# Adaptive-norm layer with convolution, sparse attention and a Strassen-style feed-forward block

A Trainium2 kernel in Tile, and a series of changes to it. Each change is traced through the code, then its result is given.

The kernel processes 512 tokens of width 2048 and splits most matmul operands into a high and a low part, so that `mm3` forms each product with three matmuls accumulated in PSUM. An `Order` object records the instructions issued through it with their read and write extents, plans a timetable across the engines, and emits the instructions in planned order, holding each first write of tag "m" until one of the NMAIN slots has been given. The projection phase interleaves the `w_kv` and `w_cv` steps with a generator, `work`, which streams modulation weights through `ring`, normalizes tokens and prepares their split forms. Attention uses tiles of attc, and attc and stage belong to `front`. After `front.close()` a last `Order` runs the rest of the output projection and the feed-forward part from ffp and mainp tiles, with DRAM tiles holding intermediate results.

## The inputs

The reference program's inputs, by name, type and shape:

~~~text
x: float32 [1, 512, 2048]
c: float32 [1, 2048]
w_ada: float32 [1, 2048, 12288]
b_ada: float32 [1, 12288]
norm1_g: float32 [1, 2048]
w_in: float32 [1, 2048, 5656]
conv_w: float32 [1, 3, 1024]
conv_b: float32 [1, 1024]
cmp_pe_k: float32 [1, 32, 128]
cmp_pe_v: float32 [1, 32, 128]
cmp_w1_k: float32 [1, 4096, 256]
cmp_w2_k: float32 [1, 256, 128]
cmp_w1_v: float32 [1, 4096, 256]
cmp_w2_v: float32 [1, 256, 128]
gnorm_conv_g: float32 [1, 1024]
gnorm_attn_g: float32 [1, 1024]
w_out: float32 [1, 2048, 2048]
norm2_g: float32 [1, 2048]
w_ff1: float32 [1, 2048, 8192]
w_ff2: float32 [1, 8192, 2048]
normf_g: float32 [2048]
~~~

## The kernel

This version passes the check below. Parts that the changes do not touch are left out, as marked.

~~~python
import math
from itertools import cycle
from contextlib import ExitStack
import concourse.bass as bass
import concourse.tile as tile
from concourse import mybir
from concourse._compat import with_exitstack
F32 = mybir.dt.float32
F32R = mybir.dt.float32r
BF16 = mybir.dt.bfloat16
AF = mybir.ActivationFunctionType
OP = mybir.AluOpType
AX = mybir.AxisListType
P = 128
T = 512
D = 2048
NK = D // P
HD = 128
NG = 2
NR = 4
NQ = T // P
NCMP = (T - 32) // 16 + 1
EPS = 1e-6
NEG = -1e30
BIG = 3e38
SCALE = HD ** -0.5
BLOB = 1088
SLOT = 1024
WIDE = 1088
SHIFT = 16
VEC_W = 336 + 88
CST_W = 1281 - 1152 + 80
NMAIN = 29
NSIDE = 7
NWA = 8
NBANK = 6
NCV = 7
NU = 6
SLACK = 1.0
SOON = 10.0
STAND = 10.0
LATER = 1.3
BURST = 1.0
SPARE = 2.0
TABLE = 1.28
ROOM = 1.0
EARLIER = 30.0
NGATE = 10
KEEP = 0.0
V_BADA, V_N1, V_CW, V_CB, V_GC, V_GA, V_N2, V_NF, V_C, V_ID, V_END = \
    0, 96, 112, 136, 144, 152, 160, 176, 192, 208, 336
C_COS, C_SIN, C_MASK, C_CMASK, C_ROW, C_END = 0, 512, 1024, 1152, 1280, 1281
M_SH1, M_SC1, M_G1, M_SH2, M_SC2, M_G2 = range(6)
class Order:
    RATE, RUSH = 340e3, 365e3
    class Node:
        __slots__ = ("i", "eng", "call", "cost", "lag", "size", "preds", "succs", "late", "loose", "born",
                     "begin", "ready", "left", "lane", "slack", "due")
    def __init__(self, tc, tag, count, passes=1, pace=0.000456, rush=0.0, rate=RATE):
        self.tc, self.tag, self.count, self.passes = tc, tag, count, passes
        self.lane, self.kept, self.slack, self.wide, self.pace = 0, set(), 0.0, (0.11, 0.00182), pace
        self.rush, self.rate = rush, rate
        self.nodes, self.past, self.seen, self.rings = [], {}, {}, {}
        self.outer, self.loose, self.due, self.extra = set(), False, 0.0, 0.0
        for e in ("tensor", "vector", "scalar", "sync", "gpsimd"):
            setattr(self, e, Order.Engine(self, e, getattr(tc.nc, e)))
    class Engine:
        def __init__(self, order, name, real):
            self.order, self.name, self.real = order, name, real
        def __getattr__(self, op):
            def record(*args, **kw):
                self.order.record(self.name, op, getattr(self.real, op), args, kw)
            return record
# ... lines 74 to 96 left out
    def meet(x, y):
        return any(a <= d and c <= b for a, b in x for c, d in y)
    @staticmethod
    def within(x, y):
        return all(any(c <= a and b <= d for c, d in y) for a, b in x)
    @staticmethod
    def width(ap):
        n = 1
        for _, c in list(ap.ap)[1:]:
            n *= c
        return n
# ... lines 108 to 135 left out
    def record(self, eng, op, real, args, kw):
# ... lines 137 to 150 left out
        for ap in outs + ins:
# ... lines 152 to 154 left out
            if name not in self.seen:
                self.seen[name] = []
                self.past[name] = []
                if ap.space != bass.MemoryType.DRAM and ap.tensor.tag == self.tag and name in read:
                    self.outer.add(name)
                elif ap.space != bass.MemoryType.DRAM and name not in read and name not in self.outer:
                    tag, bufs = ap.tensor.tag, ap.tensor.tag_meta.bufs
                    if tag == self.tag:
# ... lines 163 to 169 left out
        for ap in ins:
            name, at = Order.extent(ap)
            if name in self.past:
                x.preds.update(i for i, w, to in self.past[name] if w and Order.meet(at, to))
        for ap in outs:
            name, at = Order.extent(ap)
            x.preds.update(i for i, w, to in self.past[name] if Order.meet(at, to))
            self.past[name] = [h for h in self.past[name] if not Order.within(h[2], at)]
            self.past[name].append((x.i, True, at))
        for ap in ins:
            name, at = Order.extent(ap)
            if name in self.past:
                self.past[name].append((x.i, False, at))
# ... lines 183 to 186 left out
    def keep(self, tile):
        self.kept.add(tile.name)
    def emit(self):
        nodes = self.nodes
        t, ideal, fixed, best = 0.0, {}, None, None
        for x in nodes:
# ... lines 193 to 195 left out
            for i in x.preds:
                nodes[i].succs.append(x.i)
        for n in range(self.passes):
            total, out = self.plan(ideal, t, fixed)
            if best is None or total < best[0]:
                best = total, [(x.begin, x.i) for x in out]
            ideal = {x.i: x.begin for x in nodes if x.eng == "tensor" and not x.loose}
            if n % 4 == 3:
                end = total
                for i in sorted(ideal, key=lambda i: -ideal[i]):
                    end -= nodes[i].cost
                    ideal[i] = min(ideal[i], end)
            t = total
            fixed = sorted(ideal, key=lambda i: (ideal[i], i)) if n % 2 == 0 else None
# ... lines 210 to 213 left out
        for _, i in sorted(best[1]):
            ins = self.tc.keep_in_program_order(nodes[i].call())
            if nodes[i].born:
                if prev is not None:
                    self.tc.add_manual_dep(
# ... lines 219 to 222 left out
    def plan(self, ideal, t, fixed):
# ... lines 224 to 231 left out
        for x in reversed(nodes):
            move = x.cost + x.lag if not x.size else 2.5 + x.size / Order.RATE
            x.late = min([nodes[s].late - (move if nodes[s].eng != x.eng or x.eng not in ("tensor", "vector") else x.cost)
                          for s in x.succs] + [ideal.get(x.i, t + 10.0 - x.due)])
        free = dict.fromkeys(("tensor", "vector", "scalar", "sync", "gpsimd"), 0.0)
        wire = 0.0
        ready = {e: [] for e in free}
        lanes = {}
# ... lines 240 to 252 left out
        while len(out) < len(nodes):
            best = None
            for e in free:
# ... lines 256 to 259 left out
                for x, k, q in c:
                    at = max(free[e], x.ready + x.slack, wire - 2.0 if x.size else 0.0)
                    if x.born:
                        last = max(rank[n] for n in x.born)
                        if last >= len(given):
                            continue
                        at = max(at, given[last])
                    key = (at, k, x.late, x.i)
                    if best is None or key < best[0]:
                        best = key, x, q
            (at, *_), x, q = best
            e = x.eng
            if q is not None:
                q.pop()
            else:
                ready[e].remove(x)
            x.begin = at
            free[e] = at + x.cost
            end = at + x.cost + x.lag
            if x.size:
                wire = max(wire, at + 1.5)
                wire += x.size / (Order.RUSH if wire < self.rush else self.rate)
                end = wire + (2.2 if wire < self.rush else 2.3 if e == "gpsimd" else 0.7)
            for n in ends.get(x.i, ()):
                users[n] -= 1
                if not users[n] and (n in rank or n in self.outer) and n not in self.kept:
                    if len(given) < len(mine):
                        given.append(max([end] + given[-1:]))
            for s in x.succs:
                y = nodes[s]
                y.left -= 1
                y.ready = max(y.ready, free[e] if e == y.eng and e in ("tensor", "vector") else end)
                if not y.left and (y.eng != "tensor" or y.loose):
                    ready[y.eng].append(y)
            out.append(x)
        return max(free.values()), out
@with_exitstack
def hybrid_layer(ctx: ExitStack, tc: tile.TileContext, a, out):
    nc = tc.nc
    PSUM = bass.MemoryType.PSUM
    consts = ctx.enter_context(tc.tile_pool(name="consts", bufs=1))
    small = ctx.enter_context(tc.tile_pool(name="small", bufs=4))
    mainp = ctx.enter_context(tc.tile_pool(name="mainp", bufs=NMAIN))
    dram = ctx.enter_context(tc.tile_pool(name="dram", bufs=1, space=bass.MemoryType.DRAM))
    front = ExitStack()
    attc = front.enter_context(tc.tile_pool(name="attc", bufs=1))
    stage = front.enter_context(tc.tile_pool(name="stage", bufs=2))
    def slot(dtype=F32, name="m"):
        return mainp.tile([P, SLOT], dtype, name=name, tag="m")
    def pair(dtype=F32, name="m"):
        return slot(dtype, name)[:, :2 * T].rearrange("p (a b) -> p a b", a=2)
    proj = ExitStack()
    psp = proj.enter_context(tc.tile_pool(name="psp", bufs=8, space=PSUM))
    banks = cycle([psp.tile([P, T], F32, name="ps") for _ in range(8)])
    def bank():
        return next(banks)
    vec = consts.tile([P, VEC_W], F32, name="vec")[:, :V_END]
    eps = consts.tile([P, 1], F32, name="eps")
    ones = consts.tile([P, P], F32, name="ones")
    junk = small.tile([P, 1], F32, name="junk", bufs=1)
    fill = bank()
    def filler(engine, by=None):
        by = ones[:, None, :].to_broadcast([P, NQ, P]) if by is None else by
        cols = fill if len(by.shape) == 3 else fill[:, :by.shape[-1]]
        return engine.matmul(cols, ones, by, start=True, stop=True)
    tc.keep_in_program_order(nc.vector.memset(ones, 1.0))
    tc.keep_in_program_order(nc.vector.memset(eps, EPS))
    tc.keep_in_program_order(nc.scalar.activation(junk, eps, AF.Tanh))
    for _ in range(2):
        tc.keep_in_program_order(filler(nc.tensor))
    xs = [pair(name="x2") for _ in range(NK // 2)]
    nc = order = Order(tc, xs[0].tensor.tag, NMAIN, passes=16, pace=0.000444, rush=40.0, rate=325e3)
    order.wide = (0.225, 0.00178)
    ts = [small.tile([P, T], F32, name="t", tag="t", bufs=5) for _ in range(5)]
    scr, temps = ts[0].bitcast(BF16), cycle(ts[1:])
    accums = cycle([small.tile([P, T], F32, name="sacc", tag="acc2k", bufs=2) for _ in range(2)])
    kslc = [attc.tile([P, 2, 32 + T], F32R, name=f"kslc{g}") for g in range(NG)]
    vcmp = attc.tile([P, NG, 2, P], F32R, name="vcmp")
    causal = attc.tile([P, T], F32, name="causal")
    whl = [stage.tile([P, 2 * WIDE], F32R, name="wh") for _ in range(2)]
    whl = cycle([[t[:, :BLOB], t[:, WIDE:WIDE + BLOB]] for t in whl])
    wraw = cycle([stage.tile([P, WIDE], F32, name="raw", bufs=3)[:, :BLOB] for _ in range(3)])
    accs = cycle([small.tile([P, 2], F32, name="acc") for _ in range(4)])
    def temp(shape=(P, T), dtype=F32, name=None):
        t = next(temps)[:, :math.prod(shape[1:])].bitcast(dtype)
        if len(shape) == 4:
            return t.rearrange("p (a b c) -> p a b c", b=shape[2], c=shape[3])
        return t if len(shape) == 2 else t.rearrange("p (a b) -> p a b", b=shape[2])
    def accum(name=None):
        return next(accums)
    class lane:
        def __init__(self, n):
            self.n = n
        def __enter__(self):
            self.n, order.lane = order.lane, self.n
        def __exit__(self, *_):
            order.lane = self.n
    class wanted:
        def __enter__(self):
            order.due = SOON
        def __exit__(self, *_):
            order.due = 0.0
    class floating:
        def __enter__(self):
            order.loose = True
        def __exit__(self, *_):
            order.loose = False
# ... lines 367 to 379 left out
    def split(dst, src):
        nc.scalar.activation(dst[:, 0], src, AF.Copy)
        nc.vector.tensor_tensor(out=dst[:, 1], in0=src, in1=dst[:, 0].bitcast(F32), op=OP.subtract)
    def mm3(ps, lh, ll, rh, rl, start, stop, more=False):
        nc.tensor.matmul(ps, lh, rh, start=start, stop=False, skip_group_check=more)
        nc.tensor.matmul(ps, lh, rl, start=False, stop=False, skip_group_check=more)
        nc.tensor.matmul(ps, ll, rh, start=False, stop=stop, skip_group_check=more)
# ... lines 387 to 392 left out
    cst = attc.tile([P, CST_W], F32, name="cst")[:, :C_END - C_CMASK]
# ... lines 394 to 397 left out
    mod = consts.tile([P, 96], F32, name="mod")
    aff = consts.tile([P, 2 * NK], F32, name="aff")
    cs = [pair(name="cs") for _ in range(2)]
    csd = [dram.tile([P, 2, T], F32, name=f"csd{i}") for i in range(2)]
    half = small.tile([P, 72], F32, name="half", bufs=1)[:, :NK]
    nc.scalar.activation(half, vec[:, V_C:V_ID], AF.Tanh, scale=0.5)
    nc.vector.tensor_scalar(half, half, 1.0, 0.5, op0=OP.add, op1=OP.mult)
    sc = small.tile([P, NK], F32, name="sc", bufs=1)
    nc.vector.tensor_tensor(out=sc, in0=half, in1=vec[:, V_C:V_ID], op=OP.mult)
    nc.scalar.activation(junk, half[:, 0:1], AF.Sqrt)
    first_b = small.tile([P, NK], F32, name="bg", bufs=1)
    nc.vector.scalar_tensor_tensor(out=first_b, in0=vec[:, V_BADA + M_SC1 * NK:V_BADA + M_SC1 * NK + NK], scalar=1.0,
                                   in1=vec[:, V_N1:V_N1 + NK], op0=OP.add, op1=OP.mult)
    part_done = set()
    turn = [2]
    def dot(w, i, acc):
        nc.vector.scalar_tensor_tensor(out=scr, in0=w, scalar=1.0, in1=cs[i].rearrange("p a b -> p (a b)"),
                                       op0=OP.mult, op1=OP.mult, accum_out=acc[i])
    late = attc.tile([P, 3, 2, NK], F32, name="late")
    LATE = {M_G1: 0, M_SC2: 1, M_SH2: 2}
    counted = dict.fromkeys(LATE, 0)
    def halves_of(n):
        which, k = divmod(n, NK)
        if which == M_G2:
            return [mod[:, m:m + 1] for m in (n, M_SC1 * NK + k)]
        if which not in LATE:
            acc = next(accs)
            return [acc[:, i:i + 1] for i in range(2)]
        return [late[:, LATE[which], i, k:k + 1] for i in range(2)]
    def bias_in(n, acc):
        which, k = divmod(n, NK)
        if which == M_G2:
            return
        if which in LATE:
# ... lines 432 to 434 left out
            c = slice(which * NK, which * NK + NK)
            v = late[:, LATE[which]]
            nc.vector.tensor_tensor(out=mod[:, c], in0=v[:, 0], in1=v[:, 1], op=OP.add)
            nc.vector.tensor_tensor(out=mod[:, c], in0=mod[:, c], in1=vec[:, V_BADA + c.start:V_BADA + c.stop],
# ... lines 439 to 448 left out
    def ada_steps(n):
        acc = halves_of(n)
        for i in range(2):
            w = ring[turn[0] % (4 if 0 in part_done else NWA)]
            turn[0] += 1
            order.slack = SLACK if n // NK not in (M_SC1, M_SH1) else 0.0
            nc.sync.dma_start(out=w, in_=a["w_ada"][2 * n + i])
            order.slack = 0.0
            dot(w, i, acc)
            order.slack = 0.0
            if i:
                bias_in(n, acc)
            yield 1.25
    def col(which, k):
        return mod[:, which * NK + k:which * NK + k + 1]
    def row_norm(bank, square, width, dst, t0=0, t1=NQ, slack=0.0, spread=0.0, table=None):
        total = bank()
        order.slack = slack
        for t in range(t0, t1):
            nc.tensor.matmul(total[:, t:t + 1], square[:, t * P:(t + 1) * P], ones[:, 0:1],
                             start=True, stop=True)
            order.slack = 0.0
        return row_bcast(bank, total[:, t0:t1], width, dst[:, t0 * P:t1 * P], spread, table)
    def row_bcast(bank, total, width, dst, spread=0.0, table=None):
        n = total.shape[-1]
        rs = small.tile([P, NQ], F32, name="rs")[:, :n]
# ... lines 475 to 483 left out
        for t in range(n):
            nc.tensor.matmul(ps[:, t * P:(t + 1) * P], rs[:, t:t + 1].to_broadcast([P, P]), ident,
                             start=True, stop=True)
            order.slack = 0.0
        if dst is not None:
            nc.scalar.activation(dst, ps[:, :n * P], AF.Copy)
        return ps
    def modulate(x, k, which, sh):
        t = temp(name="tmod")[:, :x.shape[-1]]
        nc.scalar.activation(t, x, AF.Identity, scale=aff[:, which * NK + k:which * NK + k + 1],
                                 bias=col(sh, k))
        return t
    def scale_col(which, k, sc, g, n=1):
        nc.vector.scalar_tensor_tensor(out=aff[:, which * NK + k:which * NK + k + n],
                                       in0=mod[:, sc * NK + k:sc * NK + k + n], scalar=1.0,
                                       in1=vec[:, g + k:g + k + n], op0=OP.add, op1=OP.mult)
    side = proj.enter_context(tc.tile_pool(name="side", bufs=NSIDE, reuse_waits="tile"))
    spreads = [bank() for _ in range(4)]
    lead = bank()
    def across(dst, cols, slack=0.0):
        order.slack = slack
        for t in range(cols.shape[-1]):
            nc.tensor.matmul(dst[:, t * P:(t + 1) * P], cols[:, t:t + 1].to_broadcast([P, P]), ident,
                             start=t == 0, stop=True, skip_group_check=True)
            order.slack = 0.0
    for i in range(2):
# ... lines 510 to 516 left out
    across(spreads[2], sc[:, 2 * NQ:3 * NQ])
    nc.tensor.matmul(lead[:, P:P + 1], row, ones[:, 0:1], start=True, stop=True)
    nc.scalar.activation(aff[:, 0:1], lead[:, P:P + 1], AF.Identity, scale=vec[:, V_N1:V_N1 + 1],
                         bias=first_b[:, 0:1])
    across(spreads[3], sc[:, 3 * NQ:])
    for i in range(NQ - 1):
        if i % 2 == 0:
            nc.vector.tensor_copy(cs[i // 2][:, i % 2], spreads[i])
        else:
            nc.scalar.activation(cs[i // 2][:, i % 2], spreads[i], AF.Copy)
    hs, us = [None] * NK, []
    part = {}
# ... lines 529 to 531 left out
    sides = [side.tile([P, 2, T], F32R, name="h") for _ in range(NSIDE)]
    norm, spare = [None], [None]
    def raw_tokens(k):
        if k % 2 == 0:
            nc.sync.dma_start(out=xs[k // 2], in_=a["xt"][k // 2])
        x, u = xs[k // 2][:, k % 2], sides[k]
        if k < 2:
            nc.scalar.activation(u[:, 0], x, AF.Copy, scale=aff[:, k:k + 1])
        if k == 0:
            nc.scalar.activation(cs[1][:, 1], spreads[3], AF.Copy)
            order.nodes[-1].preds.add(len(order.nodes) - 2)
        t = temp(name="tmod")
# ... lines 544 to 548 left out
    def squares(i):
        if 2 * i >= NU:
            nc.sync.dma_start(out=xs[i], in_=a["xt"][i])
        sq = pair(name="sq2")
        nc.scalar.activation(sq, xs[i], AF.Square)
        order.nodes[-1].preds.add(us[min(i + 4, len(us) - 1)])
        if norm[0] is None:
            norm[0] = sq
        else:
            nc.vector.tensor_tensor(out=norm[0], in0=norm[0], in1=sq, op=OP.add)
    def root(st):
        sq = norm[0]
        nc.vector.tensor_tensor(out=sq[:, 0], in0=sq[:, 0], in1=sq[:, 1], op=OP.add)
        with floating():
            order.slack = ROOM
            for t in range(NQ):
                nc.tensor.matmul(st[:, t:t + 1], sq[:, 0, t * P:(t + 1) * P], ones[:, 0:1], start=t == 0, stop=True,
                                 skip_group_check=True)
                order.slack = 0.0
            rs = small.tile([P, NQ], F32, name="rs")
            nc.scalar.activation(rs, st[:, :NQ], AF.Sqrt, scale=1.0 / D, bias=eps)
            nc.vector.reciprocal(rs, rs)
            across(st, rs, ROOM)
        nc.scalar.activation(rb, st, AF.Copy)
    def tokens(k):
        x = xs[k // 2][:, k % 2]
        order.slack = STAND if k > NU + 1 else 0.0
        nc.vector.tensor_tensor(out=x, in0=x, in1=rb, op=OP.mult)
        order.slack = 0.0
        h = sides[k % NSIDE] if NU <= k < NU + NSIDE else pair(F32R, name="h_m")
        t = modulate(x, k, 0, M_SH1)
        nc.scalar.activation(h[:, 0], t, AF.Copy)
        return k, h, t
    def low(k, h, t):
        nc.vector.tensor_tensor(out=h[:, 1], in0=t, in1=h[:, 0].bitcast(F32), op=OP.subtract)
        hs[k] = h
    wb = small.tile([P, 16], F32, name="wb", bufs=1)
    def shifted():
        while spare[0] is None:
            yield 0.1
        st = spare[0]
        br = pair(name="br").rearrange("p a b -> p (a b)")[:, :NU * P]
        for k in range(0, NU, NQ):
            n = min(NQ, NU - k)
            with floating():
                across(st, mod[:, M_SH1 * NK + k:M_SH1 * NK + k + n], SPARE)
            nc.scalar.activation(br[:, k * P:(k + n) * P], st[:, :n * P], AF.Copy)
        for n in range(8 + NCV):
            w = ring[turn[0] % NWA][:, :NU * P]
            turn[0] += 1
            order.slack = SLACK
            nc.sync.dma_start(out=w, in_=a["w_t"][n])
            order.slack = 0.0
            nc.vector.scalar_tensor_tensor(out=scr[:, :NU * P], in0=w, scalar=1.0,
                                           in1=br, op0=OP.mult, op1=OP.mult, accum_out=wb[:, n:n + 1])
            yield 0.15 * NU
        turn[0] += turn[0] % 2
    def biased(grp):
        for n in range((8, NCV)[grp]):
            nc.scalar.activation(part[grp, n], part[grp, n], AF.Identity, bias=wb[:, 8 * grp + n:8 * grp + n + 1])
    def rope(dst, ps):
        t = pair(name="rt")
        nc.vector.tensor_tensor(out=t[:, 0], in0=ps, in1=cos, op=OP.mult)
        yield 0.65
        nc.vector.tensor_tensor(out=t[0:64, 1], in0=ps[64:128], in1=sin[64:128], op=OP.mult)
        yield 0.65
        nc.vector.tensor_tensor(out=t[64:128, 1], in0=ps[0:64], in1=sin[0:64], op=OP.mult)
        yield 0.65
        nc.vector.tensor_tensor(out=dst, in0=t[:, 0], in1=t[:, 1], op=OP.add)
# ... lines 618 to 638 left out
    def work():
        late = None
        for k in range(NU, NK):
            for w in (M_SC1, M_SH1):
                for n, cost in enumerate(ada_steps(w * NK + k)):
                    yield cost
                    if late is not None and n == 0:
                        low(*late)
                        late = None
                        yield 0.7
            late = tokens(k)
            yield 0.9
        low(*late)
        yield 0.7
        for k in range(NU):
            yield from ada_steps(M_SH1 * NK + k)
        yield from shifted()
        for k in range(NU):
            low(*tokens(k))
            yield 1.3
        while todo:
            yield from ada_steps(todo.pop(0))
    BY_PART = (0, 1, 2, 3)
    stretches = [(0, 0, NU), (1, 0, NU), (0, NU, 8), (1, NU, 10), (0, 8, NK), (1, 10, NK)]
    steps = [(("w_kv", "w_cv")[grp], k) for grp, k0, k1 in stretches for k in range(k0, k1)]
    begins = {(grp, k0) for grp, k0, _ in stretches}
    finals = {(grp, k1 - 1) for grp, _, k1 in stretches}
    steps.append(("w_conv", 0))
    def blob(s):
        name, k = steps[s]
        return weights(a[name][k], cols=NCV * P if name == "w_cv" else 1024, fast=s == 0)
    raw_tokens(0)
    w = blob(0)
    for _ in ada_steps(M_SC1 * NK + 1):
        pass
    plain = list(range(NK // 2))
    flow = work()
    clock, ready = 0.0, 0.0
    for s, (name, k) in enumerate(steps[:-1]):
        grp = 0 if name == "w_kv" else 1
        width = (8, NCV)[grp]
        first, last = (grp, k) in begins and k == 0, (grp, k) in finals
        if (grp, k) in begins:
            ps = [bank() for _ in range(width)]
            for n in range(width) if k else ():
                if k == NU:
                    nc.vector.tensor_tensor(out=ps[n], in0=part[grp, n], in1=rb, op=OP.mult)
                elif n % 2:
                    nc.vector.tensor_copy(ps[n], part[grp, n])
                else:
                    nc.scalar.activation(ps[n], part[grp, n], AF.Copy)
            spare[0] = bank() if grp else None
        wh, wl = w
        h = sides[k] if k < NU else hs[k]
        if s in BY_PART:
            for j, (w_, h_) in enumerate(((wh, 0), (wl, 0), (wh, 1))):
                for n in range(width):
                    nc.tensor.matmul(ps[n], w_[:, n * P:(n + 1) * P], h[:, h_], start=first and j == 0,
                                     stop=False, skip_group_check=True)
        for n in range(width) if s not in BY_PART else ():
            c = slice(n * P, (n + 1) * P)
            mm3(ps[n], wh[:, c], wl[:, c], h[:, 0], h[:, 1], first, k == NK - 1, True)
        ready += 0.7 * width
        if s < NU - 1:
            raw_tokens(s + 1)
            w = blob(s + 1)
            if s + 2 < NU:
                for _ in ada_steps(M_SC1 * NK + s + 2):
                    pass
        else:
            w = blob(s + 1)
            clock += 1.2
            nxt = steps[s + 1][1]
            if s == 2 * NU - 2:
                while plain:
                    squares(plain.pop(0))
                root(spare[0])
            while s + 1 >= 2 * NU and hs[nxt] is None and steps[s + 1][0] != "w_conv":
                clock += next(flow)
        if s > 4 and plain:
            squares(plain.pop(0))
        if last:
            for n in range(width):
                if (grp, n) not in part:
                    if n % 2 == 0:
                        pp = pair(name="part")
                    part[grp, n] = pp[:, n % 2]
                nc.scalar.activation(part[grp, n], ps[n], AF.Copy)
        while s >= 2 * NU and clock < ready - 1.0:
            clock += next(flow)
        if s == 14:
            nc.sync.dma_start(out=cst, in_=a["cst"][:, C_CMASK:])
            nc.sync.dma_start(out=causal[:, T - P:], in_=a["cst"][:, C_MASK:C_CMASK])
            nc.sync.dma_start(out=rot, in_=a["cst"][:, C_COS:C_MASK].rearrange("p (a b) -> p a b", a=2))
            nc.vector.memset(causal[:, :T - P], 0.0)
    while hs[NU - 1] is None:
        next(flow)
    for grp in range(2):
        biased(grp)
    for cost in keys():
        pass
    part_done.add(0)
    while turn[0] % 2:
        next(flow)
    for i in range(2):
        order.slack = KEEP
        nc.gpsimd.dma_start(out=csd[i], in_=cs[i])
        order.slack = 0.0
    both = [next(banks) for _ in range(8)]
    banks, others = cycle(both[:NBANK]), cycle(both[NBANK:])
    def other():
        return next(others)
    def more_ada(n):
        for _ in range(min(n, len(todo))):
            m = todo.pop(0)
            acc = halves_of(m)
            for i in range(2):
                w = ring[turn[0] % 4]
                turn[0] += 1
                order.slack = SLACK
                nc.sync.dma_start(out=w, in_=a["w_ada"][2 * m + i])
# ... lines 760 to 765 left out
    def tick():
        if background:
            try:
                with lane(-1):
                    next(background[0])
            except StopIteration:
                background.pop(0)
# ... lines 773 to 802 left out
        def load(blk):
            both = []
            for which in range(2):
                w = slot(name="sw")[:, :1024]
                nc.sync.dma_start(out=w, in_=a["cmp_w1"][which * 8 + blk])
                both.append((w, len(order.nodes) - 1))
            return both
# ... lines 810 to 893 left out
    gates = attc.tile([P, NQ, NG, NR, 3], F32, name="gates")
# ... lines 895 to 922 left out
    def head(n):
        q = pair(F32R, name="q")
        with wanted():
            for _ in rope_split(q, raws[n], SCALE):
                pass
        qs.append(q)
    def mixed(j):
        y = ys[j // 2][:, j % 2]
        nc.vector.scalar_tensor_tensor(out=y, in0=y, scalar=vec[:, V_GC + j:V_GC + j + 1], in1=rc,
                                       op0=OP.mult, op1=OP.mult)
        m = pair(F32R, name="mix")
        with wanted():
            split(m, y)
        mix.append(m)
# ... lines 937 to 973 left out
    pa = att.enter_context(tc.tile_pool(name="pa", bufs=8, reuse_waits="tile"))
    psw = att.enter_context(tc.tile_pool(name="psw", bufs=2, space=PSUM, reuse_waits="tile"))
    pss = att.enter_context(tc.tile_pool(name="pss", bufs=3, space=PSUM, reuse_waits="tile"))
    pst = att.enter_context(tc.tile_pool(name="pst", bufs=2, space=PSUM, reuse_waits="tile"))
    psv = att.enter_context(tc.tile_pool(name="psv", bufs=1, space=PSUM, reuse_waits="tile"))
    ssq = attc.tile([P, NG, NQ], F32, name="ssq")
# ... lines 980 to 983 left out
    pws = cycle([psw.tile([P, T], F32, name="pw") for _ in range(2)])
    scores = cycle([pss.tile([P, T], F32, name="s") for _ in range(3)])
    turned = cycle([pst.tile([P, T], F32, name="pt") for _ in range(2)])
    pvs = cycle([psv.tile([P, T], F32, name="pv")])
    ps_ = cycle([pa.tile([P, T], F32, name="p") for _ in range(8)])
    tts = cycle([pa.tile([P, 2, T], F32R, name="tt", bufs=3) for _ in range(3)])
    pcs = cycle([attc.tile([P, NR + 3, 32], F32, name="pc", bufs=2) for _ in range(2)])
    cols4 = {n: cycle([small.tile([P, NR], F32, name=n) for _ in range(4)]) for n in ("nm", "sm", "cf", "rs")}
# ... lines 992 to 1004 left out
    def attention(g, qb):
        L = (qb + 1) * P
# ... lines 1007 to 1097 left out
    tot = small.tile([P, NQ], F32, name="tot")
# ... lines 1099 to 1138 left out
    front.close()
    nc = order = Order(tc, x1[0].tensor.tag, NMAIN, pace=0.000444)
    order.wide = (0.235, 0.00205)
    ffn = ExitStack()
    ffp = ffn.enter_context(tc.tile_pool(name="ffp", bufs=2, reuse_waits="tile"))
    psf = ffn.enter_context(tc.tile_pool(name="psf", bufs=8, space=PSUM, reuse_waits="tile"))
    HT = T // 2
    rw = cycle([ffp.tile([P, 1024], F32, name="rw", tag=f"rw{i}", bufs=1) for i in range(6)])
    hl = cycle([ffp.tile([P, 2048 + 4 * SHIFT], F32R, name="hl", tag=f"hl{i}", bufs=1) for i in range(3)][::-1])
    class Low:
        def __init__(self, t, at, moved):
            self.t, self.at, self.moved = t, at, moved
        def __getitem__(self, cols):
            a, b = cols[1].start, cols[1].stop
            o = self.at + (SHIFT if self.moved and a >= 7 * P else 0)
            return self.t[:, o + a:o + b]
        def parts(self):
            return [slice(0, 7 * P), slice(7 * P, 8 * P)] if self.moved else [slice(0, 8 * P)]
    place = [0]
    ffp.tile([P, SHIFT], F32, name="shift", bufs=1)
    sg = {t: cycle([ffp.tile([P, 1024], d, name="sg", bufs=2) for _ in range(2)])
          for t, d in (("first", F32R), ("sums", F32), ("last", F32R))}
    gt = cycle([ffp.tile([P, 2, 2, HT], F32R, name="gt", bufs=3) for _ in range(3)])
    gb = cycle([ffp.tile([P, 2, HT], F32R, name="gb", bufs=1)])
    p1s = cycle([ffp.tile([P, HT], F32, name="p1", bufs=3) for _ in range(3)])
    banks = [psf.tile([P, T], F32, name="pf") for _ in range(8)]
    banks = cycle(banks[2:] + banks[:2])
    LO, HI = slice(0, HT), slice(HT, T)
    halves = (LO, HI)
    whole = slice(0, T)
    def bankf():
        return next(banks)
    def raw_blob(src):
        raw = next(rw)
        nc.sync.dma_start(out=raw, in_=src)
        return raw
    def hl_tile(moved=False):
        t, o = next(hl), place[0] * SHIFT
        return t[:, o:o + 1024], Low(t, 1024 + o, moved)
    def hilo(dst, src, minus=False):
        high, low = dst
        nc.scalar.activation(high, src, AF.Copy, scale=-1.0 if minus else 1.0)
        for c in low.parts() if isinstance(low, Low) else [slice(0, 1024)]:
            x, h = src[:, c], high[:, c].bitcast(F32)
            if minus:
                nc.vector.scalar_tensor_tensor(out=low[:, c], in0=x, scalar=-1.0, in1=h,
                                               op0=OP.mult, op1=OP.subtract)
            else:
                nc.vector.tensor_tensor(out=low[:, c], in0=x, in1=h, op=OP.subtract)
        return dst
    def square_into(sacc, xm, c, first):
        if first:
            nc.scalar.activation(sacc[:, c], xm, AF.Square)
        else:
            sq = temp(name="sq")[:, c]
            nc.scalar.activation(sq, xm, AF.Square)
            nc.vector.tensor_tensor(out=sacc[:, c], in0=sacc[:, c], in1=sq, op=OP.add)
    def residual(ps, m, c):
        xm = x1[m // 2][:, m % 2, c]
        nc.vector.scalar_tensor_tensor(out=xm, in0=ps, scalar=col(M_G1, m), in1=xm,
                                       op0=OP.mult, op1=OP.add)
        square_into(sacc, xm, c, m == 0)
    x1d = [dram.tile([P, 2, T], F32, name=f"x1d{i}") for i in range(NK // 2)]
    sacc = accum()
    def gates_left():
        again = [slot(name="cs")[:, :1024] for _ in range(2)]
        for i in range(2):
            nc.sync.dma_start(out=again[i], in_=csd[i].rearrange("p a b -> p (a b)"))
        wide = [slot(name="wa")[:, :1024] for _ in range(4)]
        for k in range(NK - NGATE, NK):
# ... lines 1209 to 1222 left out
    for k in range(8):
        wh, wl = oa[k] if k < 2 else hilo(hl_tile(), raw_blob(a["w_oa"][k]))
        for i in range(8):
            s = slice(i * P, (i + 1) * P)
            mm3(pm[i], wh[:, s], wl[:, s], mixa[k][:, 0], mixa[k][:, 1], k == 0, k == 7)
    for i in range(8):
        residual(pm[i][:, whole], i, whole)
        if i % 2:
            nc.gpsimd.dma_start(out=x1d[i // 2], in_=x1[i // 2])
    place[0] = 1
    kept = []
    for i in range(8):
        if i < 3:
            dst = hl_tile()
        elif i == 3:
            dst = [next(sg["first"]) for _ in range(2)]
        elif i == 4:
            dst = [next(gt).rearrange("p a b c -> p (a b c)")
                   for _ in range(2)]
        else:
            dst = [slot(F32R, name="kw")[:, :1024] for _ in range(2)]
        kept.append(hilo(dst, raw_blob(a["w_oa2"][i])))
    def late_out(hf):
        ps = [bankf() for _ in range(4)]
        for i in range(8):
            wh, wl = kept[i]
            for k in range(8):
                s = slice(k * P, (k + 1) * P)
                mm3(ps[i % 4][:, halves[i // 4]], wh[:, s], wl[:, s], mixa[k][:, 0, halves[hf]],
                    mixa[k][:, 1, halves[hf]], k == 0, k == 7)
        for i in range(8):
            c = halves[hf]
            residual(ps[i % 4][:, halves[i // 4]], 8 + i, c)
            if i % 2:
                j = 4 + i // 2
                nc.gpsimd.dma_start(out=x1d[j][:, :, c], in_=x1[j][:, :, c])
    B1, U6, T5, B2, T7, B3, T4 = range(7)
    r2 = accum("rc")
    tok = [[None] * 4 for _ in range(7)]
    def tslot():
        return slot(F32R, name="tk")[:, :4 * HT].rearrange("p (k h t) -> p k h t", k=2, h=2)
    def tsplit(dst, src):
        nc.scalar.activation(dst[:, :, 0], src, AF.Copy)
        nc.vector.tensor_tensor(out=dst[:, :, 1], in0=src, in1=dst[:, :, 0].bitcast(F32), op=OP.subtract)
    def sub(dst, x, y, op=OP.subtract):
        nc.vector.tensor_tensor(out=dst, in0=x, in1=y, op=op)
# ... lines 1269 to 1278 left out
    def half_norm(hf, dst):
        with floating():
            row_norm(bankf, sacc, D, dst, 2 * hf, 2 * hf + 2, ROOM, ROOM)
    def low_tokens():
        for kp in range(8):
            normed(kp, 0)
            for u, i in ((0, B1), (1, B2)):
                if kp % 2 == 0:
                    tok[i][kp // 2] = tslot()
                split(tok[i][kp // 2][:, kp % 2], x1[kp][:, u, LO])
# ... lines 1289 to 1308 left out
    def operands(raw, n, minus=False):
        def tile(i):
            return hl_tile(n < 6 or n % 7 == i)
        a11, a21, a22, a12 = raw
        s1, s2 = [next(sg["sums"]) for _ in range(2)]
        sub(s1, a21, a22, OP.add)
        sub(s2, s1, a11, OP.add)
# ... lines 1316 to 1323 left out
        yield hilo(tile(6), a22)
    def run(ps, w, toks, first, last, base=0, n=8, c=LO):
        wh, wl = w
        for k in range(n):
            s = slice((base + k) * P, (base + k + 1) * P)
            t = toks[k // 2][:, k % 2]
            mm3(ps[:, c], wh[:, s], wl[:, s], t[:, 0], t[:, 1], first and k == 0, last and k == n - 1, True)
    CHAIN = {B1: ("a", True, False), U6: ("b", True, False), T5: ("c", True, False),
             B2: ("a", False, True), T7: ("b", False, False), B3: ("c", False, True),
             T4: ("b", False, True)}
    gd = [[[dram.tile([P, 2, 2, HT], F32R, name=f"g{f}_{i}_{j}") for j in range(2)] for i in range(7)]
          for f in range(8)]
    g12d = [dram.tile([P, 2, 2, HT], F32R, name=f"g7_{j}") for j in range(2)]
    def outcome(p, x, y, zv):
# ... lines 1338 to 1342 left out
        for src, idx in ((x, (B1, B2)), (z, (T5, T7)), (v, (U6, T4))):
            g = next(gt)
            tsplit(g, src)
            for j in range(2):
                nc.gpsimd.dma_start(out=gd[p // 4][idx[j]][p % 4 // 2][:, p % 2], in_=g[:, j])
        for j, dst in enumerate((gd[p // 4][B3], g12d) if p >= 28 else (gd[p // 4][B3],)):
            g = temp((P, 2, HT), F32R, name="g12") if j else next(gb)
            split(g, y[:, j])
            nc.gpsimd.dma_start(out=dst[p % 4 // 2][:, p % 2], in_=g)
    def ff1(p):
        raw = [raw_blob(a["w_f1"][p, b]) for b in range(4)]
        ps = {}
        x, y = temp((P, 2, HT), name="gx"), temp((P, 2, HT), name="gy")
        for i, w in enumerate(operands(raw, p, True)):
            ch, first, last = CHAIN[i]
            if first:
                ps[ch] = bankf()
            run(ps[ch], w, tok[i], first, True)
            b = ps[ch][:, :HT]
            if i == B1:
                p1 = next(p1s)
                nc.scalar.activation(p1, b, AF.Copy)
            elif i == U6:
                sub(y[:, 1], p1, b)
            elif i == T5:
                sub(y[:, 0], b, p1, OP.add)
            elif i == B2:
                nc.scalar.activation(x[:, 0], b, AF.Relu)
            elif i == T7:
# ... lines 1372 to 1382 left out
    NP = 3
# ... lines 1384 to 1441 left out
    ngate = consts.tile([P, NK], F32, name="ngate")
# ... lines 1443 to 1447 left out
    def update(m, c, src, neg=False):
        xm = x1[m // 2][:, m % 2, c]
        gate = ngate[:, m:m + 1] if neg else col(M_G2, m)
        nc.vector.scalar_tensor_tensor(out=xm, in0=src, scalar=gate, in1=xm, op0=OP.mult, op1=OP.add)
    def final(m, c, alone=None):
        xm = x1[m // 2][:, m % 2, c]
        if alone is not None:
            nc.scalar.activation(alone, xm, AF.Square)
        else:
            square_into(sacc, xm, c, m == (c == HI))
        nc.scalar.activation(xm, xm, AF.Copy, scale=vec[:, V_NF + m:V_NF + m + 1])
    def finish_high():
        c = halves[1]
        with floating():
            row_norm(bankf, sacc, D, rf, 2, 4, LATER, 0.4)
        scale_high(0, 6)
# ... lines 1464 to 1472 left out
    def finish_low(parts):
        total = bankf()
        def add(n):
            for t in range(2):
                nc.tensor.matmul(total[:, t:t + 1], parts[n][:, t * P:(t + 1) * P], ones[:, 0:1], start=n == t == 0,
                                 stop=n == len(parts) - 1, skip_group_check=True)
# ... lines 1479 to 1482 left out
        rs = small.tile([P, NQ], F32, name="rs")[:, :2]
# ... lines 1484 to 1501 left out
    def shared(mp):
        update(2 * mp, HI, base[mp])
        update(2 * mp + 1, HI, base[mp], True)
        update(2 * mp + 1, LO, base[mp], True)
    def residual_pairs():
# ... lines 1507 to 1510 left out
        if len(base) < len(x1):
            for e in ([next(temps) for _ in range(2)] if base else [spare]):
                base.extend(e[:, j * HT:(j + 1) * HT] for j in range(e.shape[1] // HT))
            if len(base) > 4:
                temps = cycle([next(temps) for _ in range(3)])
    def plain(q):
        g12 = [tslot() for _ in range(2)]
        for j in range(2):
# ... lines 1519 to 1616 left out
    def tiles(w):
        k, n = w.shape
        h = k // 1024
        return w.reshape(h, 8, P, n // P, P).transpose(3, 0, 2, 1, 4).reshape(h * n // P, P, 1024)
    def cols(v):
        return v.reshape(-1, P).T
    def quads(w):
        w = w.reshape(-1, 2, 2, P, 1024)
        return np.stack([w[:, 0, 0], w[:, 1, 0], w[:, 1, 1], w[:, 0, 1]], axis=1)
# ... lines 1626 to 1654 left out
OUT_SHAPE = (2, D * T // 2)
def unpack(out):
    import numpy as np
    low = out[0].reshape(2, 2, P, 2, T).transpose(1, 2, 0, 3, 4).reshape(T // 2, D)
    high = out[1].reshape(NK // 2, P, 2, T // 2).transpose(3, 0, 2, 1).reshape(T // 2, D)
    return np.concatenate([low, high]).reshape(1, T, D)
def kernel(**inputs):
# ... lines 1662 to 1667 left out
    args = {k[3:]: nc.dram_tensor(k, v.shape, mybir.dt.from_np(v.dtype), kind="ExternalInput").ap()
            for k, v in arrays.items()}
    out = nc.dram_tensor("out", OUT_SHAPE, F32, kind="ExternalOutput").ap()
# ... lines 1671 to 1675 left out
~~~

## The check

Each version is built for the chip and then run in the instruction-level simulator with its race detector on. The run must end, and the outputs must be finite and agree with the reference within bounds. A version can fail by a data race (a PSUM bank conflict among them), a semaphore race, a deadlock, NaN or inf, wrong values, a read of memory that it has not written, or a refusal by the build. The simulator fills memory that was never written with NaN and refuses most reads of bytes that still belong to an earlier tile. Tile gives a tile its slot at its first write; tiles of one tag take their slots in the order in which the code first writes them, while other ready work may be reordered; a deadlock over slots is found when the kernel is built.

## Change 1, to the kernel above

~~~diff
--- before.py
+++ after.py
@@ -278,8 +278,8 @@
             end = at + x.cost + x.lag
             if x.size:
                 wire = max(wire, at + 1.5)
-                wire += x.size / (Order.RUSH if wire < self.rush else self.rate)
-                end = wire + (2.2 if wire < self.rush else 2.3 if e == "gpsimd" else 0.7)
+                wire += x.size / (Order.RUSH if wire < self.rush else Order.RATE)
+                end = wire + (2.8 if wire < self.rush else 2.3 if e == "gpsimd" else 0.7)
             for n in ends.get(x.i, ()):
                 users[n] -= 1
                 if not users[n] and (n in rank or n in self.outer) and n not in self.kept:
@@ -328,7 +328,7 @@
     for _ in range(2):
         tc.keep_in_program_order(filler(nc.tensor))
     xs = [pair(name="x2") for _ in range(NK // 2)]
-    nc = order = Order(tc, xs[0].tensor.tag, NMAIN, passes=16, pace=0.000444, rush=40.0, rate=325e3)
+    nc = order = Order(tc, xs[0].tensor.tag, NMAIN, passes=16, pace=0.000444, rush=40.0)
     order.wide = (0.225, 0.00178)
     ts = [small.tile([P, T], F32, name="t", tag="t", bufs=5) for _ in range(5)]
     scr, temps = ts[0].bitcast(BF16), cycle(ts[1:])
@@ -413,7 +413,7 @@
     def dot(w, i, acc):
         nc.vector.scalar_tensor_tensor(out=scr, in0=w, scalar=1.0, in1=cs[i].rearrange("p a b -> p (a b)"),
                                        op0=OP.mult, op1=OP.mult, accum_out=acc[i])
-    late = attc.tile([P, 3, 2, NK], F32, name="late")
+    late = attc.tile([P, 4, 2, NK], F32, name="late")
     LATE = {M_G1: 0, M_SC2: 1, M_SH2: 2}
     counted = dict.fromkeys(LATE, 0)
     def halves_of(n):
~~~

The change plans every transfer past the rush window at Order.RATE, lengthens the rush completion estimate to 2.8, and gives late a fourth plane. Two things are to be checked: whether the order that emit derives keeps the NMAIN slots of tag "m" free of a circular wait, and whether each ffp tile waits for every tile of front whose bytes it now overlaps.

Both edited expressions in `plan` feed `wire` and `end`, and through them the planned times. A successor becomes ready at `end`, or at `free[e]` on the same TensorE or VectorE; `end` exceeds `wire`, which is at least `at + 1.5`, so `sorted(best[1])` still places every node after its predecessors. A first write of tag "m" is passed over while `last >= len(given)`, a comparison of counts that no rate enters, and it starts no earlier than `given[last]`; each entry that the loop appends to `given` is at or after the `end` of a tile's last user. Each slot wait therefore points backward in the emitted order, and no circle closes.

The two later `Order` objects have `rush=0.0` and `rate=RATE`, so the 2.8 never applies there and their transfers were planned at 340e3 already. Waits of ffp tiles follow the bytes assigned, and a tile's release depends on all its accessors. The accessors of front's tiles need no ffp tile: even the matmuls that read `oa`, recorded after ffp was opened, come first on TensorE there and use only `oa`, `mixa` and `pm`, so the waits run one way. LATE still names planes 0 to 2.

Verdict: it passes the check.

Result: the version passed the check.

## Change 2, to the kernel above

~~~diff
--- before.py
+++ after.py
@@ -413,7 +413,7 @@
     def dot(w, i, acc):
         nc.vector.scalar_tensor_tensor(out=scr, in0=w, scalar=1.0, in1=cs[i].rearrange("p a b -> p (a b)"),
                                        op0=OP.mult, op1=OP.mult, accum_out=acc[i])
-    late = attc.tile([P, 3, 2, NK], F32, name="late")
+    late = attc.tile([P, 4, 2, NK], F32, name="late")
     LATE = {M_G1: 0, M_SC2: 1, M_SH2: 2}
     counted = dict.fromkeys(LATE, 0)
     def halves_of(n):
@@ -1233,7 +1233,7 @@
     kept = []
     for i in range(8):
         if i < 3:
-            dst = hl_tile()
+            dst = hl_tile(True)
         elif i == 3:
             dst = [next(sg["first"]) for _ in range(2)]
         elif i == 4:
~~~

The change gives late a fourth plane and has the first three entries of kept place their last 128 low columns SHIFT further along. Two things are to be checked: whether every slice of wl that late_out reads maps to columns hilo wrote inside the hl tile, and whether ffp tiles reusing front's bytes wait for every earlier tile they now overlap.

`place[0]` is 1 when kept is built, so `hl_tile(True)` returns columns 16:1040 for the high part and a `Low` based at 1040. `hilo` walks `low.parts()`: columns 0:896 land at 1040:1936, and 896:1024, whose start equals `7 * P`, land SHIFT further at 1952:2080. The tile has 2112 columns. `late_out` reads `wl[:, s]` in 128-column slices through the same `__getitem__`: k from 0 to 6 falls inside 1040:1936 and k = 7 is exactly 1952:2080. The gap 1936:1952 belongs to no slice, and high and low do not overlap. Every column read was written.

late grows from 384 to 512 bytes per partition, so tiles of front may sit 128 bytes higher. ffp is opened after `front.close()` with `reuse_waits="tile"`; its waits come from the byte ranges assigned, and the release waited for depends on every accessor of the earlier tile. Those accessors use no ffp tile: even the matmuls that read `oa`, recorded after ffp was opened, come first on TensorE there and use only `oa`, `mixa` and `pm`. The waits hold at the new addresses and cannot close a circle.

Verdict: it passes the check.

Result: the version passed the check.

## Change 3, on top of change 2

~~~diff
--- before.py
+++ after.py
@@ -1239,6 +1239,10 @@
         elif i == 4:
             dst = [next(gt).rearrange("p a b c -> p (a b c)")
                    for _ in range(2)]
+        elif i == 5:
+            dst = [next(sg["sums"]).bitcast(F32R) for _ in range(2)]
+        elif i == 6:
+            dst = [next(sg["last"]) for _ in range(2)]
         else:
             dst = [slot(F32R, name="kw")[:, :1024] for _ in range(2)]
         kept.append(hilo(dst, raw_blob(a["w_oa2"][i])))
~~~

The change places kept[5] in the tiles of sg["sums"], viewed as F32R, and kept[6] in those of sg["last"], instead of in four mainp slots. Two things are to be checked: whether the slots behind sg["first"], sg["sums"] and sg["last"] allow these first writes and lifetimes, and whether kept[5] and kept[6] stay intact until the last late_out has read them.

The three entries of `sg` all come from `ffp.tile([P, 1024], d, name="sg", bufs=2)`. With no `tag=`, the name is the tag, so six tiles share two slots. `kept[3]` writes both tiles of `sg["first"]`, which fills the two slots. For `kept[5]`, the first statement of `hilo`, `nc.scalar.activation(high, src, AF.Copy, ...)`, is the first write of a "sums" tile and needs a third slot.

A slot returns only when a "first" tile has had its last read. `late_out` covers one half of the tokens per call, so its calls for LO and HI both read `kept[3]` and `kept[5]`. Those i = 5 matmuls wait for `kept[5]` to be written, the write waits for a slot, and the slot waits for the second call's reads of `kept[3]`. The circle is closed.

Later overwriting is not at issue: `operands` writes "sums" behind the recorded reads. `kept[6]` would need the same two slots again, but `kept[5]` blocks first.

Verdict: it deadlocks.

Result: the version deadlocked.

~~~text
DeadlockException: Deadlock detected!
Tile sg_5497 (needed by I-6007, InstActivation from kernel.py::142) is waiting for a slot of tag 'sg' (without tag= or offset=, a tile's tag is its name) of pool 'ffp' (bufs=2); all of that tag's slots are held by sg_5495, sg_5496.
If the tiles on a line above must be live at the same time, raise bufs= for their tag or give some of them another tag.
  line 1675, in kernel: with tile.TileContext(nc) as tc:
~~~

## Change 4, to the kernel above

~~~diff
--- before.py
+++ after.py
@@ -413,7 +413,7 @@
     def dot(w, i, acc):
         nc.vector.scalar_tensor_tensor(out=scr, in0=w, scalar=1.0, in1=cs[i].rearrange("p a b -> p (a b)"),
                                        op0=OP.mult, op1=OP.mult, accum_out=acc[i])
-    late = attc.tile([P, 3, 2, NK], F32, name="late")
+    late = attc.tile([P, 4, 2, NK], F32, name="late")
     LATE = {M_G1: 0, M_SC2: 1, M_SH2: 2}
     counted = dict.fromkeys(LATE, 0)
     def halves_of(n):
@@ -659,7 +659,7 @@
         while todo:
             yield from ada_steps(todo.pop(0))
     BY_PART = (0, 1, 2, 3)
-    stretches = [(0, 0, NU), (1, 0, NU), (0, NU, 8), (1, NU, 10), (0, 8, NK), (1, 10, NK)]
+    stretches = [(0, 0, NU), (1, 0, NU), (0, NU, 7), (1, NU, 10), (0, 7, NK), (1, 10, NK)]
     steps = [(("w_kv", "w_cv")[grp], k) for grp, k0, k1 in stretches for k in range(k0, k1)]
     begins = {(grp, k0) for grp, k0, _ in stretches}
     finals = {(grp, k1 - 1) for grp, _, k1 in stretches}
@@ -715,7 +715,7 @@
                 root(spare[0])
             while s + 1 >= 2 * NU and hs[nxt] is None and steps[s + 1][0] != "w_conv":
                 clock += next(flow)
-        if s > 4 and plain:
+        if s > 1 and plain:
             squares(plain.pop(0))
         if last:
             for n in range(width):
~~~

The change adds a plane to late, ends the third stretch at 7 instead of 8, and lets squares start after step 1. Two things are to be checked: whether the earlier sq tiles and the new step order leave the NMAIN slots of tag "m" without a circular wait, and whether ffp tiles reusing front's bytes wait for every earlier tile they now overlap.

`squares` now pops `plain` at steps 2 to 9. `raw_tokens(0)`, `raw_tokens(2)` and `raw_tokens(4)` load xs[0], xs[1] and xs[2], the last at step 3, before `squares(2)` at step 4; from i = 3 `squares` loads its own pair. The first sq stays as `norm[0]`, and each other ends with its add. At `squares(7)` the count, with each ring entry taken as a slot, is eight xs, two cs, eight ring entries, four part pairs, `norm[0]` and one sq: 24 of 29. Each stretch still takes eight banks, the loop on `hs[nxt] is None` supplies each token, and k = 7 restores part through the copy branch, into banks whose written bits earlier matmuls have set over all 512 columns, so its matmuls add. `plan` places a first write only when `given` has its entry, at or after that time, so slot waits point backward and no circle forms.

late is 128 bytes longer, so tiles of front may move. ffp tiles are created after `front.close()`, and their waits follow the assigned bytes, each on a release that depends on all accessors of the older tile. Those accessors wait on nothing in ffp: even the matmuls that read `oa`, recorded after ffp was opened, come first on TensorE there and use only `oa`, `mixa` and `pm`, so every overlap is ordered.

Verdict: it passes the check.

Result: the version passed the check.

## Change 5, on top of change 2

~~~diff
--- before.py
+++ after.py
@@ -715,7 +715,7 @@
                 root(spare[0])
             while s + 1 >= 2 * NU and hs[nxt] is None and steps[s + 1][0] != "w_conv":
                 clock += next(flow)
-        if s > 4 and plain:
+        if s > 1 and plain:
             squares(plain.pop(0))
         if last:
             for n in range(width):
@@ -740,10 +740,6 @@
     part_done.add(0)
     while turn[0] % 2:
         next(flow)
-    for i in range(2):
-        order.slack = KEEP
-        nc.gpsimd.dma_start(out=csd[i], in_=cs[i])
-        order.slack = 0.0
     both = [next(banks) for _ in range(8)]
     banks, others = cycle(both[:NBANK]), cycle(both[NBANK:])
     def other():
~~~

The change lets squares start after step 1 and removes the two gpsimd stores of cs into csd. Two things are to be checked: whether csd is written before gates_left loads it into again, and whether each xs pair is loaded, and the NMAIN slots suffice, when squares runs from step 2 on.

`csd` is a pair of DRAM tiles, [P, 2, T] each, meant to carry cs past the point where its slots are given up. The two removed `nc.gpsimd.dma_start(out=csd[i], in_=cs[i])` stores were the copy from cs, and each filled its whole tile. The load in `gates_left`, `nc.sync.dma_start(out=again[i], in_=csd[i].rearrange("p a b -> p (a b)"))`, is unchanged. With the stores gone there is no producer for that load to be ordered behind, and it fetches memory in its initial state. The simulator fills such memory with NaN, so the first tile read, csd[0], is NaN in every element. The loop over the last NGATE columns in `gates_left` comes after this load.

The other edit is harmless. `squares(0)` to `squares(2)` at steps 2 to 4 follow `raw_tokens(0)`, `raw_tokens(2)` and `raw_tokens(4)`, and later calls load their own xs. At `squares(7)`, with each ring entry taken as a slot, eight xs, two cs, eight ring entries, four part pairs, `norm[0]` and one sq make 24 of 29 slots. The fault is the missing copy alone.

Verdict: it produces NaN or inf.

Result: the version produced NaN or inf.

~~~text
NonfiniteError: csd0_134 has 131072 nan elements, 100%
~~~
